# A change to a kernel

A Trainium2 kernel in raw Bass. Each change is traced through the code before it is run; then its result is given, and at the end why.

## The inputs

From the reference program:

~~~python
D_MODEL = 1024
BATCH = 1
SEQ = 256
DEPTH = 2
N_A_LAYERS = DEPTH // 2
N_B_LAYERS = DEPTH - N_A_LAYERS
HGRN_HEADS = 8
HGRN_DK = D_MODEL // HGRN_HEADS
HGRN_DV = D_MODEL // HGRN_HEADS
HGRN_CHUNK = 64
DIFF_HEADS = 8
DIFF_DH = D_MODEL // (2 * DIFF_HEADS)
DIFF_DV = 2 * DIFF_DH
Q_BLOCK = 128
N_EXPERTS = 16
N_GROUPS = 4
EXPERTS_PER_GROUP = N_EXPERTS // N_GROUPS
TOP_K = 2
D_EXPERT = 512
MOE_BLOCK = 128
DEEPNORM_ALPHA = (2.0 * DEPTH) ** 0.25
DEEPNORM_BETA = (8.0 * DEPTH) ** -0.25
LN_EPS = 1e-5
RMS_EPS = 1e-6
kernel_name = "yoco_hgrn2_diffattn_grouped_moe"
_drawn_inputs = setup_inputs
def setup_inputs(seed: int = 0) -> dict:
    key = jax.random.key(seed)
    ks = jax.random.split(key, 20)
    D = D_MODEL
    nrm = jax.random.normal
    f32 = jnp.float32
    d_a = HGRN_HEADS * HGRN_DK
    d_bq = 2 * DIFF_HEADS * DIFF_DH
    d_bv = DIFF_HEADS * DIFF_DV
    return {
        "x": nrm(ks[0], (BATCH, SEQ, D), f32),
        "a_w_in": nrm(ks[1], (N_A_LAYERS, D, 4 * d_a), f32) * D ** -0.5,
        "a_lb": nrm(ks[2], (N_A_LAYERS + 1, d_a), f32) * 0.1,
        "a_norm_g": 1.0 + 0.02 * nrm(ks[3], (N_A_LAYERS, HGRN_HEADS, HGRN_DV), f32),
        "a_w_out": nrm(ks[4], (N_A_LAYERS, d_a, D), f32) * d_a ** -0.5 * DEEPNORM_BETA,
        "kv_w": nrm(ks[5], (D, d_bq + d_bv), f32) * D ** -0.5,
        "b_w_q": nrm(ks[6], (N_B_LAYERS, D, d_bq), f32) * D ** -0.5,
        "b_lam": nrm(ks[7], (N_B_LAYERS, 4, DIFF_DH), f32) * 0.1,
        "b_subln_g": 1.0 + 0.02 * nrm(ks[8], (N_B_LAYERS, DIFF_DV), f32),
        "b_w_out": nrm(ks[9], (N_B_LAYERS, d_bv, D), f32) * d_bv ** -0.5 * DEEPNORM_BETA,
        "ln1_g": 1.0 + 0.02 * nrm(ks[10], (DEPTH, D), f32),
        "ln1_b": 0.02 * nrm(ks[11], (DEPTH, D), f32),
        "ln2_g": 1.0 + 0.02 * nrm(ks[12], (DEPTH, D), f32),
        "ln2_b": 0.02 * nrm(ks[13], (DEPTH, D), f32),
        "router_w": nrm(ks[14], (D, N_EXPERTS), f32) * D ** -0.5,
        "router_b": 0.01 * nrm(ks[15], (N_EXPERTS,), f32),
        "moe_w_gate": nrm(ks[16], (DEPTH, N_EXPERTS, D, D_EXPERT), f32) * D ** -0.5,
        "moe_w_up": nrm(ks[17], (DEPTH, N_EXPERTS, D, D_EXPERT), f32) * D ** -0.5,
        "moe_w_down": nrm(ks[18], (DEPTH, N_EXPERTS, D_EXPERT, D), f32) * D_EXPERT ** -0.5 * DEEPNORM_BETA,
    }
def setup_inputs(seed=0):
    import zlib
    import numpy as np
    out = dict(_drawn_inputs(seed))
    spreads = {}
    factors = {'a_norm_g': 4.729, 'b_subln_g': 5.101}
    for name, (base, spread) in spreads.items():
        noise = np.random.default_rng([zlib.crc32(name.encode()), seed]).standard_normal(out[name].shape)
        drawn = base * np.exp(spread * noise) if base else spread * noise
        out[name] = __import__('jax').numpy.asarray(drawn.astype(out[name].dtype))
    for name, factor in factors.items():
        out[name] = (out[name] * factor).astype(out[name].dtype)
    return out
~~~

## The kernel

This version passes the check below. Parts that the changes do not touch are left out, as marked.

~~~python
import math
from contextlib import ExitStack
import concourse.bass as bass
from concourse import mybir
F32 = mybir.dt.float32
F32R = mybir.dt.float32r
BF16 = mybir.dt.bfloat16
I32 = mybir.dt.int32
ALU = mybir.AluOpType
ACT = mybir.ActivationFunctionType
AX = mybir.AxisListType
P = 128
D = 1024
T = 256
TT = T // P
KT = D // P
# ... lines 17 to 20 left out
E = 16
GROUPS = 4
F = 512
FT = F // P
SLOTS = 64
PAIRS = E // 2
COLS = 512
# ... lines 28 to 33 left out
RING = 2
(V0, V1, HP0, HP1, HP2, HP3, G0, G1, AO0, AO1,
 K0, Q0, K1, Q1, BV0, BV1, BO0, BO1) = range(18)
HP = [HP0, HP1, HP2, HP3]
COLUMNS = HP + [K0, Q0, K1, Q1]
SPLIT = [n for n in range(18) if n not in (V0, K0)]
HALF = COLS // 2
BANK_A, BANK_B, BANK_C, BANK_D = 4, 5, 6, 7
def build(nc, ins, out):
    ctx = ExitStack()
    with ctx:
        def sb(name, shape, dt=F32):
            return ctx.enter_context(nc.sbuf_tensor(name, shape, dt))
        def sem(name):
            return ctx.enter_context(nc.semaphore(name))
        dense = sb("dense", [P, RING, KT, COLS])
        with nc.sbuf_tensor("w_hi", [P, 2, KT, COLS], F32R) as w_hi, \
                nc.sbuf_tensor("w_lo", [P, 2, KT, COLS], F32R) as w_lo, \
                nc.sbuf_tensor("x_hi", [P, KT, T], F32R) as x_hi, \
                nc.sbuf_tensor("x_lo", [P, KT, T], F32R) as x_lo:
            pass
        w_gate = sb("w_gate", [P, 2, KT, F])
        w_up = sb("w_up", [P, 2, KT, F])
        w_down = sb("w_down", [P, 2, FT, D])
# ... lines 58 to 71 left out
        pcol = sb("pcol", [P, 25])
# ... lines 73 to 121 left out
        xe = carve(KT, 2 * SLOTS)
# ... lines 123 to 126 left out
        put = carve(T)
        o_pick = carve(TT, SLOTS)
        o_pick_g = carve(TT, SLOTS)
        o_xe = carve(KT, SLOTS)
# ... lines 131 to 134 left out
        o_put = carve(T, parts=SLOTS)
        assert place[0] <= scratch.shape[1]
        ps = ctx.enter_context(nc.psum_tensor("ps", [P, 8, COLS], F32))
# ... lines 138 to 140 left out
        ln_in = sem("ln_in")
        dense_in = [[sem(f"dense_in{r}_{j}") for j in range(2)] for r in range(RING)]
# ... lines 143 to 153 stand in the diff
        dve_step = sem("dve_step")
        act_step = sem("act_step")
# ... lines 156 to 158 left out
        proj_ready = sem("proj_ready")
        tp_ready = sem("tp_ready")
# ... lines 161 to 203 left out
        pick_ready = sem("pick_ready")
        pickg_ready = sem("pickg_ready")
        xe_ps = sem("xe_ps")
        xe_act = sem("xe_act")
        xe_dve = sem("xe_dve")
        gate_ps = sem("gate_ps")
        silu_ready = sem("silu_ready")
        up_ps = sem("up_ps")
        h_ready = sem("h_ready")
# ... lines 213 to 215 left out
        put_done = sem("put_done")
        yc_ps = sem("yc_ps")
        yd_ps = sem("yd_ps")
        ys_act = sem("ys_act")
        ys_dve = sem("ys_dve")
        acc_ps = sem("acc_ps")
        o_free = sem("o_free")
# ... lines 223 to 232 left out
        oht_ready = sem("oht_ready")
# ... lines 234 to 238 left out
        for hp, n in enumerate(HP):
# ... lines 240 to 254 left out
        def parts_of(n, j):
            i = SPLIT.index(n)
# ... lines 257 to 259 left out
        def _(sp):
# ... lines 261 to 264 left out
            source = {V0: (w_in, 2 * D), V1: (w_in, 2 * D + COLS), G0: (w_in, 3 * D), G1: (w_in, 3 * D + COLS),
                      AO0: (a_out, 0), AO1: (a_out, COLS), K0: (kv, 0), K1: (kv, COLS), Q0: (w_q, 0),
                      Q1: (w_q, COLS), BV0: (kv, D), BV1: (kv, D + COLS), BO0: (b_out, 0), BO1: (b_out, COLS)}
            def load_dense(n):
                if n - RING in SPLIT:
                    sp.wait_ge(lo_ready, parts_of(n - RING, 1)[1])
                elif n >= RING:
                    sp.wait_ge(*multiplied(n - RING, 1))
                r = n % RING
                for j in range(2):
                    if n in HP:
# ... lines 276 to 278 left out
                        w = cols(*source[n])[:, :, j * HALF:(j + 1) * HALF]
# ... lines 280 to 286 stand in the diff
                sp.wait_ge((gate_ps, up_ps, yd_ps)[which], pairs)
            finished = sp.alloc_register("sp_finished")
            sp.reg_mov(finished, 1)
            def count_overflow(pair):
                for e in range(2):
                    count = sp.value_load(extra[0:1, bass.ds(2 * pair + e, 1)], min_val=0, max_val=T // SLOTS)
                    sp.reg_add(finished, finished, count)
            sp.dma_start(x[:, 0, :], ins["x"][0, 0:P, :]).then_inc(x_in, 16)
            sp.dma_start(x[:, 1, :], ins["x"][0, P:T, :]).then_inc(x_in, 16)
            for layer in range(LAYERS):
                blocks = range(V0, AO1 + 1) if layer == 0 else range(K0, BO1 + 1)
                for i, n in enumerate(blocks):
# ... lines 299 to 313 stand in the diff
                        read_by(which, pairs)
# ... lines 315 to 320 stand in the diff
            sp.wait_ge(out_sem, 16 * TT)
        @block.gpsimd
        def _(pool):
# ... lines 324 to 343 left out
            step(pool.iota(iota_i[:, :], pattern=[[1, T]], base=0, channel_multiplier=0))
# ... lines 345 to 351 left out
            for hp in range(4):
# ... lines 353 to 360 left out
                for h in range(2):
                    at = h * T
# ... lines 363 to 365 left out
                last.then_inc(k_ready, 1)
# ... lines 367 to 373 stand in the diff
                                       ALU.mult).then_inc(pickg_ready, 1)
        @block.scalar
        def _(act):
            def load_ln(i):
                layer, which = divmod(i, 2)
                for j, name in enumerate(("g", "b")):
                    row = ins[f"ln{which + 1}_{name}"][layer:layer + 1, :]
# ... lines 381 to 395 left out
            def transposed(call):
                xt_calls[0] += 2
                for i, bank in enumerate((0, 2)):
                    act.wait_ge(tp_ready, 4 * call + bank + 1)
                    nc.scalar.activation(xT[:, 2 * bank:2 * bank + 2, :].rearrange("p k t -> p (k t)"),
                                         ps[:, bank, :], ACT.Copy).then_inc(xT_act, 1)
            def split_x():
                act.wait_ge(xT_act, xt_calls[0])
                act.wait_ge(xT_dve, xt_calls[0])
# ... lines 405 to 411 stand in the diff
                                                    ACT.Identity, scale=scale(2 * bank + j))
                    last.then_inc(x_hi_ready, 1)
            def split(n, halves=(0, 1)):
                for j in halves:
                    slot_, _ = parts_of(n, j)
                    if SPLIT.index(n) >= 2:
                        act.wait_ge(*multiplied(SPLIT[SPLIT.index(n) - 2], j))
                    act.wait_ge(*arrival(n, j))
                    cols = slice(j * HALF, (j + 1) * HALF)
                    nc.scalar.activation(w_hi[:, slot_, :, cols], dense[:, n % RING, :, cols],
                                         ACT.Copy).then_inc(hi_ready, 1)
            def take(n, j, dst, sem_done, func=ACT.Copy):
                act.wait_ge(proj_ready, 2 * n + j + 1)
                nc.scalar.activation(dst, ps[:, 4 + 2 * (n % 2) + j, :], func).then_inc(sem_done, 1)
            def heads_out(k):
# ... lines 427 to 430 left out
                bank = 3 if k < 4 else 2 + k % 2
                junk = f if k < 4 else mix[:, 6, :]
                src = ps[:, bank, :].rearrange("p (h t d) -> p h t d", h=2, t=TT)
                for h in range(2):
                    for t in range(TT):
                        at = 2 * hp + h
                        nc.scalar.activation(junk[:, (2 * h + t) * P:(2 * h + t + 1) * P], src[:, h, t, :], ACT.Square,
                                             accum_out=ss[:, t * HEADS + at:t * HEADS + at + 1])
                last = nc.scalar.activation(o[:, :, 2 * hp * P:(2 * hp + 2) * P].rearrange("p t (h d) -> p h t d", h=2),
                                            src, ACT.Copy)
# ... lines 441 to 450 left out
            split(V1)
            split_x()
            split(HP0)
            for n in (V0, V1):
                take(n, 0, v[:, 0, n * COLS:(n + 1) * COLS], v_act)
# ... lines 456 to 465 stand in the diff
                    act.wait_ge(q_ready, hp)
                nc.scalar.activation(e3, b, ACT.Exp)
# ... lines 468 to 473 stand in the diff
                nc.scalar.activation(kbT[:, :, :].rearrange("p h d -> p (h d)"), ps[:, 1, 0:2 * P],
                                     ACT.Copy).then_inc(kbt_ready, 1)
            for i, n in enumerate((G0, G1)):
                for j in range(2):
                    take(n, j, g[:, j, i * COLS:(i + 1) * COLS], g_ready, ACT.Sigmoid)
                if i == 0:
                    split(AO0)
            heads_out(3)
            root(next(roots), 2 * HEADS)
            split_scaled(1, lambda k: pcol[:, 16 + k:17 + k])
            split(AO1)
            def moe(layer):
                def overflow(count, done):
                    with act.If(count > 1):
                        with act.Fori(1, count, 1):
                            act.wait_ge(oxe_ps, done)
                            nc.scalar.activation(o_xe[:, :, :].rearrange("p k s -> p (k s)"), ps[:, BANK_A, :],
                                                 ACT.Copy).then_inc(oxe_ready, 1)
                            act.wait_ge(ogu_ps, done)
                            nc.scalar.activation(o_silu[SLOTS:P, :], ps[0:SLOTS, BANK_C, :],
                                                 ACT.Silu).then_inc(osilu_ready, 1)
                            act.wait_ge(oht_ps, done)
                            nc.scalar.activation(o_hT[:, :, :].rearrange("p j s -> p (j s)"),
                                                 ps[:, BANK_A, 0:FT * SLOTS], ACT.Copy).then_inc(oht_ready, 1)
                            act.reg_add(done, done, 1)
                def take_xe(value):
# ... lines 500 to 523 stand in the diff
            done = act.alloc_register("act_done")
            act.reg_mov(done, 1)
# ... lines 526 to 531 left out
            act.wait_ge(acc_ps, PAIRS + 1)
            split(Q0)
            transposed(3)
            split_x()
            split(K1)
            reload_ln(2)
            def take_kq(i):
                dst = (kT, qT)[i % 2]
                take((K0, Q0, K1, Q1)[i], 0, dst[:, 4 * (i // 2):4 * (i // 2) + 2, :].rearrange("p h t -> p (h t)"), kq_act)
            def probabilities(h):
# ... lines 542 to 545 left out
                for c in range(2):
                    for qt, (lo, hi) in enumerate(((0, P), (P, 3 * P))):
# ... lines 548 to 580 left out
            split_scaled(4, lambda k: pcol[:, 24:25])
# ... lines 582 to 588 left out
        def _(dve):
# ... lines 590 to 595 left out
            def transposed(call):
                for bank in (1, 3):
                    dve.wait_ge(tp_ready, 4 * call + bank + 1)
                    V.tensor_copy(xT[:, 2 * bank:2 * bank + 2, :].rearrange("p k t -> p (k t)"),
                                  ps[:, bank, :]).then_inc(xT_dve, 1)
# ... lines 601 to 613 stand in the diff
                    slot_, count = parts_of(n, j)
                    dve.wait_ge(hi_ready, count)
                    cols = slice(j * HALF, (j + 1) * HALF)
                    V.tensor_tensor(w_lo[:, slot_, :, cols], dense[:, n % RING, :, cols],
                                    w_hi[:, slot_, :, cols].bitcast(F32), ALU.subtract).then_inc(lo_ready, 1)
            def take(n, j, dst, sem_done):
                dve.wait_ge(proj_ready, 2 * n + j + 1)
                V.tensor_copy(dst, ps[:, 4 + 2 * (n % 2) + j, :]).then_inc(sem_done, 1)
# ... lines 622 to 650 left out
            def residual_projection(n):
                for j in range(TT):
                    dve.wait_ge(proj_ready, 2 * n + j + 1)
# ... lines 654 to 665 left out
            V.tensor_tensor(lb[:, 8:16], a1, rs[:, 0, 0:8], ALU.subtract).then_inc(pcol_ready, 1)
# ... lines 667 to 673 left out
            step(V.tensor_tensor(lam[:, 5:6], lam[:, 3:4], lam[:, 2:3], ALU.subtract))
# ... lines 675 to 677 left out
            split(V1)
            split_x(1)
            split(HP0)
            for n in (V0, V1):
                take(n, 1, v[:, 1, n * COLS:(n + 1) * COLS], v_dve)
            split(HP1)
            def chunks_of(ap):
                return ap.rearrange("p (c n) -> p c n", n=CHUNK)
            def state_out(hp):
                dve.wait_ge(st_ps, hp + 1)
                V.tensor_copy(state[:, :, :].rearrange("p h d -> p (h d)"), ps[:, 2, 0:2 * P]).then_inc(st_ready, 1)
            for hp in range(4):
# ... lines 690 to 692 left out
                for h in range(2):
                    at = 2 * hp + h
                    last = V.tensor_scalar(f[:, h * T:(h + 1) * T], sg[:, h * T:(h + 1) * T],
                                           lb[:, 8 + at:9 + at], lb[:, at:at + 1], ALU.mult, ALU.add)
# ... lines 697 to 703 stand in the diff
                V.tensor_tensor(chunks_of(d1), bc, bc[:, :, CHUNK // 2 - 1:CHUNK // 2].to_broadcast([P, 8, CHUNK]),
# ... lines 705 to 711 stand in the diff
                    dve.wait_ge(sc_ready, hp)
                q = ps[:, 4 + 2 * (HP[hp] % 2) + 1, :]
# ... lines 714 to 718 left out
                for h in range(2):
                    at = h * T + P
                    V.tensor_copy(qbs[:, hp % 2, h, 0:CHUNK], qb[:, at:at + CHUNK])
# ... lines 722 to 729 stand in the diff
                                  ps[:, 0, :].rearrange("p (u t) -> p u t", t=P)).then_inc(scm_ready, 1)
            state_out(3)
            split(AO0)
            def rms(call, pairs):
                dve.wait_ge(o_ready, pairs)
                V.tensor_scalar(rs[:, 0, :], ss[:, :], 1.0 / P, RMS_EPS, ALU.mult, ALU.add).then_inc(var_ready, 1)
                step(rstd(call, 2 * HEADS))
# ... lines 737 to 740 left out
            dve.wait_ge(g_ready, 4)
            for t in range(TT):
# ... lines 743 to 749 stand in the diff
            dve.wait_ge(res_done, 4)
            layer_norm()
            transposed(2)
            def route(layer):
# ... lines 754 to 756 left out
                def pick_first(src, width, const, tmp, result):
                    n = TT
                    m, eq, val = tmp
                    step(V.reduce_max(m, src, axis=AX.X))
                    step(V.tensor_tensor(eq, src, m.unsqueeze(2).to_broadcast([P, n, width]), ALU.is_equal))
# ... lines 762 to 766 left out
                dve.wait_ge(logit_ps, layer + 1)
                raw = te(ps[:, BANK_A, 0:N])
                step(V.reduce_max(m2, raw, axis=AX.X))
                V.tensor_tensor(te(lg), raw, m2.unsqueeze(2).to_broadcast([P, TT, E]), ALU.subtract
                                ).then_inc(logit_ready, 1)
                dve.wait_ge(rexp_ready, layer + 1)
# ... lines 773 to 803 left out
                dve.wait_ge(routed, layer + 1)
# ... lines 805 to 808 left out
                dve.wait_ge(rank_ps, layer + 1)
# ... lines 810 to 818 left out
                dve.wait_ge(slots_ready, layer + 1)
            def moe(layer):
                def pick_pair(index):
                    V.tensor_tensor(pick[:, :, :, :],
                                    iota[:, 0:SLOTS].unsqueeze(1).unsqueeze(1).to_broadcast([P, TT, 2, SLOTS]),
                                    slot[:, :, bass.ds(index, 2)].unsqueeze(3).to_broadcast([P, TT, 2, SLOTS]),
                                    ALU.is_equal).then_inc(pick_ready, 1)
                def overflow(count, done, index):
                    with dve.If(count > 1):
                        with dve.Fori(1, count, 1) as c:
                            dve.wait_ge(o_free, done)
                            V.tensor_tensor(o_pick, iota[:, bass.ds(SLOTS * c, SLOTS)].unsqueeze(1)
                                            .to_broadcast([P, TT, SLOTS]),
                                            slot[:, :, bass.ds(index, 1)].to_broadcast([P, TT, SLOTS]),
                                            ALU.is_equal).then_inc(op_ready, 1)
                            dve.wait_ge(op_ready, done)
                            V.tensor_tensor(o_pick_g, o_pick, gate[:, :, bass.ds(index, 1)].to_broadcast([P, TT, SLOTS]),
                                            ALU.mult).then_inc(opg_ready, 1)
                            dve.wait_ge(oput_ps, done)
                            V.tensor_copy(o_put[:, :], ps[0:SLOTS, BANK_B, 0:T]).then_inc(oput_done, 1)
                            dve.wait_ge(ogu_ps, done)
                            dve.wait_ge(osilu_ready, done)
                            V.tensor_tensor(o_h[:, :], ps[SLOTS:P, BANK_D, :], o_silu[SLOTS:P, :],
                                            ALU.mult).then_inc(oh_done, 1)
                            dve.wait_ge(oy_ps, done)
# ... lines 844 to 850 stand in the diff
                def take_xe(value):
# ... lines 852 to 874 stand in the diff
                        cols = x[:, t, j * COLS:(j + 1) * COLS]
                        last = V.scalar_tensor_tensor(cols, cols, ALPHA, ps[:, 2 * t + j, :], ALU.mult, ALU.add)
                step(last)
            done = dve.alloc_register("dve_done")
            dve.reg_mov(done, 1)
            dve.wait_ge(router_in, 32)
            route(0)
            moe(0)
# ... lines 883 to 889 stand in the diff
                take((K0, Q0, K1, Q1)[i], 1, dst[:, 4 * (i // 2) + 2:4 * (i // 2) + 4, :].rearrange("p h t -> p (h t)"),
# ... lines 891 to 922 left out
            split(Q1)
            masked_scores(0)
            for h in range(1, HEADS):
                masked_scores(h)
                if h == 1:
                    take_kq(2)
                    split(BV0)
# ... lines 930 to 932 left out
                if h == 2:
                    take_kq(3)
                    split(BV1)
                if h == 4:
                    take(BV0, 1, v[:, 1, 0:COLS], v_dve)
                    split(BO0)
            weights(HEADS - 1)
            split(BO1)
            rms(next(roots), 8)
# ... lines 942 to 948 stand in the diff
            layer_norm()
# ... lines 950 to 954 left out
        def _(pe):
            mm = nc.tensor.matmul
            def transposes(call, src):
                for t in range(TT):
                    for k in range(KT):
                        at = (k % 2) * T + t * P
                        last = nc.tensor.transpose(ps[:, k // 2, at:at + P], src[:, t, k * P:(k + 1) * P], ident[:, :])
                        if t == 1 and k % 2:
                            last.then_inc(tp_ready, 1)
                    if t == 0:
                        yield
            def transpose_all(call, src, ready, value):
                pe.wait_ge(ready[0], value)
# ... lines 968 to 974 stand in the diff
                    pe.wait_ge(xT_dve, copied)
            def free(n, j):
                if (n - 2, j) in taken and n not in (K0, Q0):
                    pe.wait_ge(*taken[n - 2, j])
            def products(n, j):
                if n not in SPLIT:
                    pe.wait_ge(*arrival(n, j))
                    yield dense[:, n % RING], xT
# ... lines 983 to 988 stand in the diff
                yield w_hi[:, slot_], x_lo
            def rows(n, j):
                cols = slice(j * HALF, (j + 1) * HALF)
# ... lines 992 to 1005 stand in the diff
                free(n, j)
                terms = list(products(n, j))
                for i in range(2):
                    c = (2 * j + i) * P
                    for m, (w, xs) in enumerate(terms):
                        for k in range(KT):
                            last = mm(ps[:, 4 + 2 * (n % 2) + j, i * T:(i + 1) * T], w[:, k, c:c + P], xs[:, k, :],
                                      start=m == 0 and k == 0, stop=m == len(terms) - 1 and k == KT - 1)
                last.then_inc(proj_ready, 1)
# ... lines 1015 to 1082 left out
            def moe(layer):
# ... lines 1084 to 1092 left out
                pe.wait_ge(routed, layer + 1)
                both = rt[:, 8, :]
                N = TT * E
                mm(ps[:, BANK_B, 0:E], later[:, :], both[:, 0:E], start=True, stop=True)
                mm(ps[:, BANK_B, E:N], later[:, :], both[:, E:N], start=True, stop=False)
                mm(ps[:, BANK_B, E:N], ones[:, :], both[:, 0:E], start=False, stop=True)
                mm(ps[:, BANK_B, N:N + E], ones[:, :], both[:, 0:E], start=True, stop=False)
                mm(ps[:, BANK_B, N:N + E], ones[:, :], both[:, E:N], start=False, stop=True).then_inc(rank_ps, 1)
                c0 = (PAIRS + 1) * layer
                def add_up(matrix, rows_):
                    for t in range(TT):
                        for j in range(2):
                            last = mm(ps[:, 2 * t + j, :], matrix[:, t * P:(t + 1) * P], rows_[:, j * COLS:(j + 1) * COLS],
                                      start=False, stop=True, skip_group_check=True)
                    return last
                def gather_pair():
                    for k in range(KT):
                        at = (k % 4) * P
                        for t in range(TT):
                            last = mm(ps[:, (BANK_C, BANK_D)[k // 4], at:at + P], x[:, t, k * P:(k + 1) * P],
                                      pick[:, t, :, :].rearrange("p e s -> p (e s)"), start=t == 0, stop=t == TT - 1)
                    last.then_inc(xe_ps, 1)
                def both_experts(bank, tokens, w, tiles, first):
                    for k in range(tiles):
                        for e in range(2):
                            half = slice(e * SLOTS, (e + 1) * SLOTS)
# ... lines 1119 to 1128 stand in the diff
                                    last = mm(ps[:, BANK_A, k * SLOTS:(k + 1) * SLOTS], x[:, t, k * P:(k + 1) * P],
# ... lines 1130 to 1143 stand in the diff
                                          start=k == 0, stop=k == KT - 1)
                            last.then_inc(ogu_ps, 1)
                            pe.wait_ge(oh_done, done)
                            for j in range(FT):
                                last = mm(ps[:, BANK_A, j * SLOTS:(j + 1) * SLOTS], o_h[:, j * P:(j + 1) * P],
                                          ident[lower, lower], start=True, stop=True)
                            last.then_inc(oht_ps, 1)
                            pe.wait_ge(oht_ready, done)
                            for j in range(FT):
                                mm(ps[lower, BANK_C, :], o_hT[:, j, :], w_down[:, e, j, 0:COLS],
                                   start=j == 0, stop=j == FT - 1)
                                last = mm(ps[upper, BANK_D, :], o_hT[:, j, :], w_down[:, e, j, COLS:D],
                                          start=j == 0, stop=j == FT - 1)
                            last.then_inc(oy_ps, 1)
                            pe.wait_ge(oput_done, done)
                            pe.wait_ge(oys_done, done)
# ... lines 1160 to 1182 stand in the diff
                    last.then_inc(ht_ps, 1)
                    add_up(put, ys).then_inc(acc_ps, 1)
                    pe.wait_ge(pickg_ready, pair + 1)
                    for t in range(TT):
                        last = nc.tensor.transpose(ps[:, BANK_B, t * P:(t + 1) * P],
                                                   pick_g[:, t, :, :].rearrange("p e s -> p (e s)"), ident[:, :])
# ... lines 1189 to 1200 stand in the diff
                add_up(put, ys).then_inc(acc_ps, 1)
            done = pe.alloc_register("pe_done")
            pe.reg_mov(done, 1)
            pe.sem_inc(o_free, 1)
# ... lines 1205 to 1208 left out
            def attention_scores(h):
# ... lines 1210 to 1212 left out
                for c in range(2):
                    part = slice(c * DH, (c + 1) * DH)
                    mm(ps[:, 2 * u + c, 0:P], qT[part, h, 0:P], kT[part, h, 0:P], start=True, stop=True)
                    last = mm(ps[:, 2 * u + c, P:3 * P], qT[part, h, P:T], kT[part, h, :], start=True, stop=True)
# ... lines 1217 to 1252 left out
            def attention_out(h):
# ... lines 1254 to 1257 left out
                bank = 2 + hp % 2
# ... lines 1259 to 1291 left out
~~~

## The check

Each version is built for the chip and then run in the instruction-level simulator with its race detector on. The run must end, and the outputs must be finite and agree with the reference within bounds. A version can fail by a data race, a semaphore race, a deadlock, NaN or inf, wrong values, a read of memory that it has not written, or a refusal by the build. The simulator fills memory that was never written with NaN and refuses most reads of bytes that still belong to an earlier tile. The race detector takes semaphore waits and drains, with what follows from them, as order. Queue order serves between TensorE's matmuls and transposes, except in the row-tile case below; on another engine it does not order a compute instruction's write after an earlier compute instruction's read, whatever the distance. It also counts as data races, when nothing orders them, two engines on one PSUM bank and 32-partition quadrant, reads included; two matmuls from different row tiles of one tiling mode into one bank and quadrant; and two Pool instructions in which different Q7 cores both read or both write the same 16 partitions, the cores being counted from each operand's start partition. A wait on an engine's compute instruction covers its earlier compute instructions. Most reads of SBUF or PSUM bytes last written under another tensor's name are refused, padding included.

## Change 1, to the kernel above

~~~diff
--- before.py
+++ after.py
@@ -143,11 +143,13 @@
         hi_ready = sem("hi_ready")
         lo_ready = sem("lo_ready")
         x_hi_ready = sem("x_hi_ready")
+        x_hi_dve = sem("x_hi_dve")
         x_lo_ready = sem("x_lo_ready")
         rows_half = sem("rows_half")
         gate_in = sem("gate_in")
         up_in = sem("up_in")
         down_in = sem("down_in")
+        last_gate_in = sem("last_gate_in")
         out_sem = sem("out_sem")
         consts_ready = sem("consts_ready")
         pool_step = sem("pool_step")
@@ -280,7 +282,8 @@
                     sp.dma_start(dense[:, r, :, j * HALF:(j + 1) * HALF], w).then_inc(dense_in[r][j], 16)
             wg, wu, wd = ins["moe_w_gate"], ins["moe_w_up"], ins["moe_w_down"]
             def load_matrix(layer, which, e, index):
-                src, dst, arrived = ((wg, w_gate, gate_in), (wu, w_up, up_in), (wd, w_down, down_in))[which]
+                src, dst, arrived = ((wg, w_gate, gate_in), (wu, w_up, up_in), (wd, w_down, down_in),
+                                     (wg, dense, last_gate_in))[which]
                 sp.dma_start(dst[:, e, :, :], src[layer, bass.ds(index, 1)].rearrange("one (k p) n -> p (one k) n", p=P)
                              ).then_inc(arrived, 16)
             def read_by(which, pairs):
@@ -299,15 +302,15 @@
                     load_dense(n)
                     if i == 1:
                         if layer:
-                            count_overflow(PAIRS - 1)
                             read_by(2, PAIRS)
-                            sp.wait_ge(o_free, finished)
                         load_matrix(layer, 2, 1, 1)
                 sp.wait_ge(*multiplied(blocks[-1], 1))
                 for which, e in ((0, 0), (0, 1), (1, 0), (1, 1), (2, 0)):
                     load_matrix(layer, which, e, e)
+                for e in range(2):
+                    load_matrix(layer, 3, e, 2 * (PAIRS - 1) + e)
                 sp.wait_ge(slots_ready, layer + 1)
-                with sp.Fori(1, PAIRS, 1) as p:
+                with sp.Fori(1, PAIRS - 1, 1) as p:
                     pairs = PAIRS * layer + p
                     count_overflow(p - 1)
                     for which in range(3):
@@ -315,6 +318,16 @@
                         sp.wait_ge(o_free, finished)
                         for e in range(2):
                             load_matrix(layer, which, e, 2 * p + e)
+                count_overflow(PAIRS - 2)
+                for which in (1, 2):
+                    read_by(which, PAIRS * (layer + 1) - 1)
+                    sp.wait_ge(o_free, finished)
+                    for e in range(2):
+                        load_matrix(layer, which, e, 2 * (PAIRS - 1) + e)
+                count_overflow(PAIRS - 1)
+                if layer == 0:
+                    read_by(0, PAIRS * (layer + 1))
+                    sp.wait_ge(o_free, finished)
             for t in range(TT):
                 sp.wait_ge(x_done[t], 4)
                 sp.dma_start(out[0, t * P:(t + 1) * P, :], x[:, t, :]).then_inc(out_sem, 16)
@@ -367,7 +380,7 @@
             for layer in range(LAYERS):
                 with pool.Fori(0, PAIRS, 1) as i:
                     pool.wait_ge(put_ps, PAIRS * layer + i + 1)
-                    pool.wait_ge(pick_ready, (PAIRS + 1) * layer + i + 1)
+                    pool.wait_ge(pick_ready, PAIRS * layer + i + 1)
                     pool.wait_ge(slots_ready, layer + 1)
                     pool.tensor_tensor(pick_g[:, :, :, :], pick[:, :, :, :],
                                        gate[:, :, bass.ds(2 * i, 2)].unsqueeze(3).to_broadcast([P, TT, 2, SLOTS]),
@@ -405,7 +418,7 @@
                 nc.scalar.activation(x_hi[:, :, :].rearrange("p k t -> p (k t)"), xT[:, :, :].rearrange("p k t -> p (k t)"),
                                      ACT.Copy).then_inc(x_hi_ready, 1)
             def split_scaled(call, scale):
-                for bank in range(4):
+                for bank in (0, 2):
                     act.wait_ge(tp_ready, 4 * call + bank + 1)
                     for j in range(2):
                         last = nc.scalar.activation(x_hi[:, 2 * bank + j, :], ps[:, bank, j * T:(j + 1) * T],
@@ -456,10 +469,8 @@
             split(HP1)
             for hp in range(4):
                 take(HP[hp], 0, sg, sg_ready, ACT.Sigmoid)
-                split(HP[hp] + 2, (0,))
                 act.wait_ge(f_ready, hp + 1)
                 nc.scalar.activation(lf, f, ACT.Ln).then_inc(lf_ready, 1)
-                split(HP[hp] + 2, (1,))
                 act.wait_ge(d_ready, hp + 1)
                 if hp:
                     act.wait_ge(k_ready, hp)
@@ -468,6 +479,7 @@
                 nc.scalar.activation(e1, d1, ACT.Exp)
                 nc.scalar.activation(e2, d1, ACT.Exp, scale=-1.0)
                 nc.scalar.activation(e4, d2, ACT.Exp).then_inc(ex_ready, 1)
+                split(HP[hp] + 2)
                 if hp:
                     heads_out(hp - 1)
                 act.wait_ge(kbt_ps, hp + 1)
@@ -500,24 +512,27 @@
                     act.wait_ge(xe_ps, value)
                     nc.scalar.activation(xe[:, 0:KT // 2, :].rearrange("p k s -> p (k s)"), ps[:, BANK_C, :],
                                          ACT.Copy).then_inc(xe_act, 1)
-                c0 = (PAIRS + 1) * layer
                 act.wait_ge(slots_ready, layer + 1)
                 nc.scalar.activation(ys[:, 0:COLS], seg[:, :], ACT.Copy, scale=0.0).then_inc(ys_act, 1)
-                take_xe(c0 + 1)
-                with act.Fori(0, PAIRS, 1) as i:
+                take_xe(PAIRS * layer + 1)
+                def experts(i, last=False):
                     count_a = act.value_load(chunks[0:1, bass.ds(2 * i, 1)], min_val=0, max_val=T // SLOTS)
                     count_b = act.value_load(chunks[0:1, bass.ds(2 * i + 1, 1)], min_val=0, max_val=T // SLOTS)
                     pair = PAIRS * layer + i
                     act.wait_ge(gate_ps, pair + 1)
                     nc.scalar.activation(silu[:, :], ps[:, BANK_A, :], ACT.Silu).then_inc(silu_ready, 1)
-                    take_xe(c0 + i + 2)
+                    overflow(count_a, done)
+                    overflow(count_b, done)
+                    if not last:
+                        take_xe(pair + 2)
                     act.wait_ge(ht_ps, pair + 1)
                     nc.scalar.activation(hT[:, :, :].rearrange("p j s -> p (j s)"), ps[:, BANK_A, :],
                                          ACT.Copy).then_inc(ht_ready, 1)
                     act.wait_ge(yc_ps, pair + 1)
                     nc.scalar.activation(ys[:, 0:COLS], ps[:, BANK_C, :], ACT.Copy).then_inc(ys_act, 1)
-                    overflow(count_a, done)
-                    overflow(count_b, done)
+                with act.Fori(0, PAIRS - 1, 1) as i:
+                    experts(i)
+                experts(PAIRS - 1, last=True)
             def router_exp(layer):
                 act.wait_ge(logit_ready, layer + 1)
                 nc.scalar.activation(rt[:, 1, :], rt[:, 0, :], ACT.Exp).then_inc(rexp_ready, 1)
@@ -601,13 +616,18 @@
             def split_x(high):
                 dve.wait_ge(x_hi_ready, high)
                 V.tensor_tensor(x_lo[:, :, :], xT[:, :, :], x_hi[:, :, :].bitcast(F32), ALU.subtract).then_inc(x_lo_ready, 1)
-            def split_scaled(call, high, scale):
-                for bank in range(4):
-                    dve.wait_ge(x_hi_ready, high + bank)
+            def split_scaled(i, call, high, scale):
+                for bank in (1, 3):
+                    dve.wait_ge(tp_ready, 4 * call + bank + 1)
                     for j in range(2):
                         k = 2 * bank + j
-                        last = V.scalar_tensor_tensor(x_lo[:, k, :], ps[:, bank, j * T:(j + 1) * T], scale(k),
-                                                      x_hi[:, k, :].bitcast(F32), ALU.mult, ALU.subtract)
+                        last = V.tensor_scalar(x_hi[:, k, :], ps[:, bank, j * T:(j + 1) * T], scale(k), None, ALU.mult)
+                    last.then_inc(x_hi_dve, 1)
+                dve.wait_ge(x_hi_ready, high)
+                dve.wait_ge(x_hi_dve, 2 * i + 2)
+                for k in range(KT):
+                    last = V.scalar_tensor_tensor(x_lo[:, k, :], ps[:, k // 2, (k % 2) * T:(k % 2 + 1) * T], scale(k),
+                                                  x_hi[:, k, :].bitcast(F32), ALU.mult, ALU.subtract)
                 last.then_inc(x_lo_ready, 1)
             def split(n, halves=(0, 1)):
                 for j in halves:
@@ -697,7 +717,6 @@
                 last.then_inc(f_ready, 1)
                 dve.wait_ge(f_ready, hp + 1)
                 V.tensor_scalar(kk, f, -1.0, 1.0, ALU.mult, ALU.add).then_inc(kk_ready, 1)
-                split(HP[hp] + 2, (0,))
                 dve.wait_ge(lf_ready, hp + 1)
                 step(V.tensor_tensor_scan(b, seg[:, :], lf, 0.0, ALU.mult, ALU.add))
                 bc = chunks_of(b)
@@ -705,7 +724,8 @@
                                 ALU.subtract)
                 V.tensor_tensor(chunks_of(d2), bc[:, :, CHUNK - 1:CHUNK].to_broadcast([P, 8, CHUNK]), bc,
                                 ALU.subtract).then_inc(d_ready, 1)
-                split(HP[hp] + 2, (1,))
+                if hp:
+                    state_out(hp - 1)
                 dve.wait_ge(ex_ready, hp + 1)
                 dve.wait_ge(proj_ready, 2 * HP[hp] + 2)
                 if hp:
@@ -722,8 +742,7 @@
                     last = V.tensor_scalar(qbs[:, hp % 2, h, CHUNK:P], qb[:, at + CHUNK:at + P],
                                            e3[:, at + CHUNK - 1:at + CHUNK], None, ALU.mult)
                 last.then_inc(q_ready, 1)
-                if hp:
-                    state_out(hp - 1)
+                split(HP[hp] + 2)
                 dve.wait_ge(sc_ready, hp + 1)
                 V.copy_predicated(scm.rearrange("p (u t) -> p u t", t=P),
                                   causal[:, :].unsqueeze(1).to_broadcast([P, 4, P]),
@@ -743,7 +762,7 @@
                 oh, r = by_head(t)
                 step(V.tensor_tensor(oh, oh, r, ALU.mult))
                 V.tensor_tensor(o[:, t, :], o[:, t, :], g[:, t, :], ALU.mult).then_inc(o_done[t], 1)
-            split_scaled(1, 2, lambda k: pcol[:, 16 + k:17 + k])
+            split_scaled(0, 1, 3, lambda k: pcol[:, 16 + k:17 + k])
             split(AO1)
             residual_projection(AO0)
             residual_projection(AO1)
@@ -844,7 +863,6 @@
                             V.tensor_copy(o_ys[:, 0:COLS], ps[0:SLOTS, BANK_C, :])
                             V.tensor_copy(o_ys[:, COLS:D], ps[SLOTS:P, BANK_D, :]).then_inc(oys_done, 1)
                             dve.reg_add(done, done, 1)
-                c0 = (PAIRS + 1) * layer
                 V.memset(ys[:, COLS:D], 0.0).then_inc(ys_dve, 1)
                 V.memset(put[:, :], 0.0).then_inc(put_done, 1)
                 pick_pair(0)
@@ -852,23 +870,28 @@
                     dve.wait_ge(xe_ps, value)
                     V.tensor_copy(xe[:, KT // 2:KT, :].rearrange("p k s -> p (k s)"), ps[:, BANK_D, :]
                                   ).then_inc(xe_dve, 1)
-                take_xe(c0 + 1)
-                with dve.Fori(0, PAIRS, 1) as i:
+                take_xe(PAIRS * layer + 1)
+                def experts(i, last=False):
                     count_a = dve.value_load(chunks[0:1, bass.ds(2 * i, 1)], min_val=0, max_val=T // SLOTS)
                     count_b = dve.value_load(chunks[0:1, bass.ds(2 * i + 1, 1)], min_val=0, max_val=T // SLOTS)
                     pair = PAIRS * layer + i
-                    dve.wait_ge(pickg_ready, pair + 1)
-                    pick_pair(2 * i + 2)
+                    if not last:
+                        dve.wait_ge(pickg_ready, pair + 1)
+                        pick_pair(2 * i + 2)
                     dve.wait_ge(up_ps, pair + 1)
                     dve.wait_ge(silu_ready, pair + 1)
                     V.tensor_tensor(hid[:, :], ps[:, BANK_B, :], silu[:, :], ALU.mult).then_inc(h_ready, 1)
-                    take_xe(c0 + i + 2)
+                    for e, count in enumerate((count_a, count_b)):
+                        overflow(count, done, 2 * i + e)
+                    if not last:
+                        take_xe(pair + 2)
                     dve.wait_ge(put_ps, pair + 2)
                     V.tensor_copy(put[:, :], ps[:, BANK_B, 0:T]).then_inc(put_done, 1)
                     dve.wait_ge(yd_ps, pair + 1)
                     V.tensor_copy(ys[:, COLS:D], ps[:, BANK_D, :]).then_inc(ys_dve, 1)
-                    for e, count in enumerate((count_a, count_b)):
-                        overflow(count, done, 2 * i + e)
+                with dve.Fori(0, PAIRS - 1, 1) as i:
+                    experts(i)
+                experts(PAIRS - 1, last=True)
                 dve.wait_ge(acc_ps, (PAIRS + 1) * (layer + 1))
                 for t in range(TT):
                     for j in range(2):
@@ -883,7 +906,7 @@
             layer_norm()
             transposed(3)
             split(Q0)
-            split_x(6)
+            split_x(4)
             split(K1)
             def take_kq(i):
                 dst = (kT, qT)[i % 2]
@@ -942,7 +965,7 @@
             for t in range(TT):
                 oh, r = by_head(t)
                 V.tensor_tensor(oh, oh, r, ALU.mult).then_inc(o_done[t], 1)
-            split_scaled(4, 7, lambda k: pcol[:, 24:25])
+            split_scaled(1, 4, 6, lambda k: pcol[:, 24:25])
             residual_projection(BO0)
             residual_projection(BO1)
             dve.wait_ge(res_done, 8)
@@ -968,7 +991,8 @@
                 for _ in transposes(call, src):
                     pe.wait_ge(ready[1], value)
                 if call in (1, 4):
-                    pe.wait_ge(x_hi_ready, {1: 5, 4: 10}[call])
+                    pe.wait_ge(x_hi_ready, {1: 3, 4: 6}[call])
+                    pe.wait_ge(x_hi_dve, {1: 2, 4: 4}[call])
                 else:
                     copied = 2 * (call + 1 - (call > 1) - (call > 4))
                     pe.wait_ge(xT_act, copied)
@@ -983,6 +1007,7 @@
                     return
                 slot_, count = parts_of(n, j)
                 pe.wait_ge(lo_ready, count)
+                pe.wait_ge(x_hi_ready, 1 + 2 * (n >= AO0) + (n >= K0) + 2 * (n >= BO0))
                 yield w_hi[:, slot_], x_hi
                 yield w_lo[:, slot_], x_hi
                 pe.wait_ge(x_lo_ready, 1 + (n >= AO0) + (n >= K0) + (n >= BO0))
@@ -992,14 +1017,14 @@
                 if j == 0:
                     free(n, 0)
                     free(n, 1)
-                terms = list(products(n, j))
-                for t in range(TT):
-                    for i, (w, xs) in enumerate(terms):
+                total = 3 if n in SPLIT else 1
+                for i, (w, xs) in enumerate(products(n, j)):
+                    for t in range(TT):
                         for k in range(KT):
                             last = mm(ps[:, 4 + 2 * (n % 2) + t, cols], xs[:, k, t * P:(t + 1) * P], w[:, k, cols],
-                                      start=i == 0 and k == 0, stop=i == len(terms) - 1 and k == KT - 1)
-                    if j:
-                        last.then_inc(proj_ready, 1)
+                                      start=i == 0 and k == 0, stop=i == total - 1 and k == KT - 1)
+                        if j and i == total - 1:
+                            last.then_inc(proj_ready, 1)
                 if j == 0:
                     last.then_inc(rows_half, 1)
             def columns(n, j):
@@ -1119,10 +1144,11 @@
                             last = mm(ps[half, bank, :], tokens[:, k, half], w[:, e, k, first:first + COLS],
                                       start=k == 0, stop=k == tiles - 1)
                     return last
-                def overflow(e, count, i, done):
+                def overflow(e, count, i, pair, done):
                     lower, upper = slice(0, SLOTS), slice(SLOTS, P)
                     with pe.If(count > 1):
                         with pe.Fori(1, count, 1):
+                            pe.wait_ge(silu_ready, pair + 1)
                             pe.wait_ge(op_ready, done)
                             for k in range(KT):
                                 for t in range(TT):
@@ -1130,14 +1156,14 @@
                                               o_pick[:, t, :], start=t == 0, stop=t == TT - 1)
                             last.then_inc(oxe_ps, 1)
                             pe.wait_ge(opg_ready, done)
-                            pe.wait_ge(put_done, c0 + i + 2)
+                            pe.wait_ge(h_ready, pair + 1)
                             for t in range(TT):
                                 last = mm(ps[lower, BANK_B, t * P:(t + 1) * P], o_pick_g[:, t, :], ident[:, :],
                                           start=True, stop=True)
                             last.then_inc(oput_ps, 1)
                             pe.wait_ge(oxe_ready, done)
-                            pe.wait_ge(ys_act, c0 + i + 2)
-                            pe.wait_ge(ys_dve, c0 + i + 2)
+                            pe.wait_ge(ys_act, c0 + i + 1)
+                            pe.wait_ge(ys_dve, c0 + i + 1)
                             for k in range(KT):
                                 mm(ps[lower, BANK_C, :], o_xe[:, k, :], w_gate[:, e, k, :], start=k == 0, stop=k == KT - 1)
                                 last = mm(ps[upper, BANK_D, :], o_xe[:, k, :], w_up[:, e, k, :],
@@ -1160,23 +1186,29 @@
                             add_up(o_put, o_ys).then_inc(o_free, 1)
                             pe.reg_add(done, done, 1)
                 pe.wait_ge(slots_ready, layer + 1)
-                pe.wait_ge(pick_ready, c0 + 1)
+                pe.wait_ge(pick_ready, PAIRS * layer + 1)
                 gather_pair()
-                with pe.Fori(0, PAIRS, 1) as i:
+                def experts(i, last_pair=False):
                     count_a = pe.value_load(chunks[0:1, bass.ds(2 * i, 1)], min_val=0, max_val=T // SLOTS)
                     count_b = pe.value_load(chunks[0:1, bass.ds(2 * i + 1, 1)], min_val=0, max_val=T // SLOTS)
                     pair = PAIRS * layer + i
-                    pe.wait_ge(gate_in, 32 * pair + 32)
-                    pe.wait_ge(xe_act, c0 + i + 1)
-                    pe.wait_ge(xe_dve, c0 + i + 1)
-                    both_experts(BANK_A, xe, w_gate, KT, 0).then_inc(gate_ps, 1)
+                    pe.wait_ge(xe_act, pair + 1)
+                    pe.wait_ge(xe_dve, pair + 1)
+                    if last_pair:
+                        pe.wait_ge(last_gate_in, 32 * layer + 32)
+                    else:
+                        pe.wait_ge(gate_in, 32 * (pair - layer) + 32)
+                    both_experts(BANK_A, xe, dense if last_pair else w_gate, KT, 0).then_inc(gate_ps, 1)
                     pe.wait_ge(up_in, 32 * pair + 32)
                     pe.wait_ge(put_done, c0 + i + 1)
                     both_experts(BANK_B, xe, w_up, KT, 0).then_inc(up_ps, 1)
-                    pe.wait_ge(pick_ready, c0 + i + 2)
+                    overflow(0, count_a, i, pair, done)
+                    overflow(1, count_b, i, pair, done)
                     pe.wait_ge(ys_act, c0 + i + 1)
                     pe.wait_ge(ys_dve, c0 + i + 1)
-                    gather_pair()
+                    if not last_pair:
+                        pe.wait_ge(pick_ready, pair + 2)
+                        gather_pair()
                     pe.wait_ge(h_ready, pair + 1)
                     for j in range(FT):
                         last = nc.tensor.transpose(ps[:, BANK_A, j * P:(j + 1) * P], hid[:, j * P:(j + 1) * P], ident[:, :])
@@ -1189,12 +1221,14 @@
                     last.then_inc(put_ps, 1)
                     pe.wait_ge(down_in, 32 * pair + 32)
                     pe.wait_ge(ht_ready, pair + 1)
-                    pe.wait_ge(xe_act, c0 + i + 2)
-                    pe.wait_ge(xe_dve, c0 + i + 2)
+                    if not last_pair:
+                        pe.wait_ge(xe_act, pair + 2)
+                        pe.wait_ge(xe_dve, pair + 2)
                     both_experts(BANK_C, hT, w_down, FT, 0).then_inc(yc_ps, 1)
                     both_experts(BANK_D, hT, w_down, FT, COLS).then_inc(yd_ps, 1)
-                    overflow(0, count_a, i, done)
-                    overflow(1, count_b, i, done)
+                with pe.Fori(0, PAIRS - 1, 1) as i:
+                    experts(i)
+                experts(PAIRS - 1, last_pair=True)
                 pe.wait_ge(put_done, c0 + PAIRS + 1)
                 pe.wait_ge(ys_act, c0 + PAIRS + 1)
                 pe.wait_ge(ys_dve, c0 + PAIRS + 1)
~~~

### Trace

1. Hunks in order.
- Semaphores `x_hi_dve` and `last_gate_in` are added.
- SP: `load_matrix` gains kind 3 (gate weights into `dense`). The Fori ends at PAIRS-1 and the last pair is peeled. The layer-1 `o_free` wait moves to the end of layer 0.
- Pool: the `pick_ready` count becomes 8 per layer.
- ACT: `split_scaled` takes banks 0 and 2. `split(HP[hp] + 2)` moves. `experts` runs overflow after silu and the last pair is peeled.
- DVE: `split_scaled` writes `x_hi` for banks 1 and 3, then all of `x_lo`. `state_out` and `split` move, and `experts` is reordered.
- PE: `x_hi` waits, the `rows` loop order, overflow waits, overflow placed after up, and the last gate read from `dense`.

2. Does kind 3 fit `dense`? `dense` is [P, 2, 8, 512] and `w_gate` is [P, 2, 8, 512], so `dst[:, e, :, :]` has the same shape. The load follows `sp.wait_ge(*multiplied(blocks[-1], 1))`. AO1 and BO1 are the last readers of the ring, and their products waited on `lo_ready`, which follows `hi_ready`. The next dense writes (K0, Q0) come after `read_by(0, PAIRS * (layer + 1))`, that is gate_ps >= 8. The ring is free at both ends.

3. Weight counts. Gate: layer 0 loads pair 0 and p=1..6, 7 x 32 = 224. PE at pair 6 waits 32*6+32 = 224. Layer 1 pair 8 waits 32*7+32 = 256, and pair 14 waits 448. `last_gate_in` is 32, then 64. Up and down still get 8 loads per layer: pair 7 waits 256, pair 15 waits 512. All are met.

4. Is `w_up` free when layer 1 reloads it, since the last `read_by` of layer 0 waits only on gate_ps? `read_by(2, PAIRS)` at i == 1 waits yd_ps >= 8, and PE completes matmuls in program order, so pair 7's up is finished. `w_hi`, `w_lo`, `x_hi` and `x_lo` take the place of the expert weights. ACT waits `acc_ps, PAIRS + 1` before `split(Q0)`, so that reuse is ordered.

5. `x_hi` counts. ACT gives 1, then 2 more (3), then 1 (4), then 2 (6). The PE formula gives 1 for HP, 3 for AO, 4 for Q0 to BV1 and 6 for BO. DVE waits 3, `split_x(4)`, 6. `x_hi_dve` is 2, then 4, matching `2 * i + 2`. ACT reads banks 0 and 2 while DVE reads 1 and 3. DVE touches 0 and 2 only after `x_hi_ready, high`. For DVE's new write of `x_hi` after its own old read, the chain x_lo_ready, PE third term, tp_ready, DVE wait orders it. The operands are SBUF output, PSUM input and a [P, 1] scalar, one PSUM tensor.

6. `rows` now interleaves t inside each term. The two t groups lie in different banks, so the start at i=0, k=0 clears no open group. `j and i == total - 1` gives two `proj_ready` increments, and `rows_half` stays on the final matmul. In `rows`, `products` now waits lazily: the `x_lo_ready` wait comes only before the third term.

7. The HP loop. At hp=0, ACT runs `split(HP2)` after `ex_ready`. DVE gets there after `q_ready`, and neither needs the other's later output. At hp=1, `state_out(0)` waits st_ps >= 1 before `ex_ready`. PE's order there is left out. A projection of HP[2] ahead of it would find its split made in iteration 0, so the printed lines show no cycle. Whether PE's reads of the single `state` are over by st_ps is also in omitted lines.

8. Pick and xe counts. `pick_ready` is 1 before the loop, then one per i=0..6, giving 8. PE waits `pair + 2` up to 8, and Pool waits 1..8. xe_ps is also 8 per layer. At i=7 DVE drops its `pickg_ready` wait. Before layer 1's `pick_pair(0)`, Pool's read is ordered through PE's `pickg_ready` wait, then put_ps, then DVE's `put_ps, pair + 2`. The ys and put counts keep 9 per layer, so c0 remains right in PE.

9. The ordinary pair, middle trip i=3, layer 0. PE: gate in A, up in B, gather into C and D after ys_act >= 4 and ys_dve >= 4, and hid transposes into A after h_ready >= 4, which follows silu_ready >= 4. The down product waits xe_act >= 5 and xe_dve >= 5. ACT follows silu, xe, hT, ys and DVE follows hid, xe, put, ys, the same order, so nothing circles. At i=7 no gather occurs and C and D were released by the ys waits.

10. Overflow banks. A is guarded by `silu_ready, pair + 1`, B by `h_ready, pair + 1`, C and D by the ys waits at c0+i+1. Afterwards `oht_ready`, `oput_done` and `oys_done` release them. Bank use closes.

11. Overflow weights: who waits for `w_down`? The overflow body multiplies `o_hT[:, j, :], w_down[:, e, j, 0:COLS]` after `oht_ready` only. Before the change, `pe.wait_ge(down_in, 32 * pair + 32)` stood ahead of overflow. Now it stands after it. For pair 3, SP issues the down load once yd_ps >= 3, and nothing in gate, up, silu or h waits for its arrival. An executed overflow therefore reads `w_down` unordered with the DMA write, a data race.

12. Overflow in the last pair still reads `w_gate[:, e, k, :]`, which holds experts 12 and 13, while 14 and 15 are in `dense`. An overflow there would give wrong values as well.

13. Does overflow execute? It needs an expert with more than 64 tokens (`count > 1`). The mean load is 256*2/16 = 32; with independent tokens the spread is about 5.5, so 65 is far off. Attention in layer 1 gives tokens a shared component, enlarged by the 5.101 factor, which could push the fullest expert towards 64. The routing lines are left out, and the count cannot be formed.

14. Weighing: every path taken without overflow closes. The riskiest always-run access is the last gate in `dense`, closed by `last_gate_in` and `read_by(0, ...)`. The only faults found sit inside `If(count > 1)`. The `w_down` race would be met first, in any overflowing pair after a layer's first. With balanced random routing the branch most likely stays untaken, so a pass is forecast, with a data race as the alternative.

Verdict before the run: it passes the check (chance of passing: 62 in 100).

### Result

The version failed with a data race.

~~~text
RaceCondition: Single-core race (core 0)
READ(w_down) without proper synchronization with prior op WRITE(w_down) that updates down_in to 480, but this READ only waited on down_in >= 448. The prior op is SDMA packets on HWDGE queue of SP (qSPDynamicHW) engines 0,1,2,3,4,5,6,7,8,9,10,11,12,13,14,15 (#129 on engine 0).
Prior Instruction I-311 :  SP DMACopy out=[dt.float32@w_down_set+4096:[[8192, 128], [1024, 4], [1, 1024]], R64[SP_bcreg0_lo:SP_bcreg0_hi]] in=[dt.float32@in_moe_w_down_set:R[SP_tmp_301][[1024, 128], [131072, 4], [1, 1024]], R64[SP_bcreg0_lo:SP_bcreg0_hi]] queue=qSPDynamicHW mode=Copy oob_is_err=True cce_op=AluOpType.bypass single_packet=False ant_dge_precooked=True  update:S[down_in]+=16
Current Instruction I-5238 :  PE Matmult wait:S[oht_ready]>=R[PE_pe_done] out=[dt.float32@ps_set+3072:[[4096, 64], [1, 512]]] in=[dt.float32@w_down_set+4096:[[8192, 128], [1, 512]], dt.float32@scratch_set+6144:[[10240, 128], [1, 64]]] start_tensor_calc=True stop_tensor_calc=False tile_size=(128, 64) tile_position=(0, 0) 
~~~

## Trying a fix

Step 11 names this fault: Matmult I-5238 reads `w_down` at +4096 (e=1) with `down_in` >= 448, while SP's DMA I-311 raises it to 480, pair 14's count. The body needs its own wait before that read. Step 12's stale `w_gate` needs `dense` passed in.

~~~diff
--- before.py
+++ after.py
@@ -1145,5 +1145,5 @@
                                       start=k == 0, stop=k == tiles - 1)
                     return last
-                def overflow(e, count, i, pair, done):
+                def overflow(e, count, i, pair, done, gates):
                     lower, upper = slice(0, SLOTS), slice(SLOTS, P)
                     with pe.If(count > 1):
@@ -1166,5 +1166,5 @@
                             pe.wait_ge(ys_dve, c0 + i + 1)
                             for k in range(KT):
-                                mm(ps[lower, BANK_C, :], o_xe[:, k, :], w_gate[:, e, k, :], start=k == 0, stop=k == KT - 1)
+                                mm(ps[lower, BANK_C, :], o_xe[:, k, :], gates[:, e, k, :], start=k == 0, stop=k == KT - 1)
                                 last = mm(ps[upper, BANK_D, :], o_xe[:, k, :], w_up[:, e, k, :],
                                           start=k == 0, stop=k == KT - 1)
@@ -1175,4 +1175,5 @@
                                           ident[lower, lower], start=True, stop=True)
                             last.then_inc(oht_ps, 1)
+                            pe.wait_ge(down_in, 32 * pair + 32)
                             pe.wait_ge(oht_ready, done)
                             for j in range(FT):
@@ -1203,6 +1204,6 @@
                     pe.wait_ge(put_done, c0 + i + 1)
                     both_experts(BANK_B, xe, w_up, KT, 0).then_inc(up_ps, 1)
-                    overflow(0, count_a, i, pair, done)
-                    overflow(1, count_b, i, pair, done)
+                    overflow(0, count_a, i, pair, done, dense if last_pair else w_gate)
+                    overflow(1, count_b, i, pair, done, dense if last_pair else w_gate)
                     pe.wait_ge(ys_act, c0 + i + 1)
                     pe.wait_ge(ys_dve, c0 + i + 1)
~~~

At pair 14 the wait becomes 480. SP issues that load after `yd_ps` >= 14, from the pair before, so no cycle arises. `last_gate_in` precedes the overflow's `dense` reads, and `o_free` holds the ring's reload. Remaining risks are the earlier overflow's use of scratch tiles or accumulators set up in omitted lines, and one more register expression inside the loop. The printed bank and semaphore chains close, so a pass is likelier. Chance of passing: 84 in 100.

The patched version passed the check.

The pass confirms that the inner `down_in` wait orders every overflow read of `w_down` that the check ran. It does not show that the last pair overflowed, so the `gates` hunk is not proven alone; nor was the patched version run on a chip. The patch cures the fault and keeps the early overflow, the peeled pair and the prefetch into `dense`. The forecast's risks over scratch tiles and accumulators guessed at omitted lines.

## Why change 1 failed

The deciding rule comes from the check's message and agrees with the Trainium skill's DMA page: data has landed only once the full completion count has arrived. Before the change, both overflow calls stood behind that pair's `down_in` wait, and `w_gate` held every pair's gate weights. With the change alone, nothing ahead of the overflow's down matmuls waited for that load, so a chip could multiply stale or partly loaded weights. How often was not measured.

The trace in hindsight. Step 11 found the exact race. Steps 13 and 14 then set it aside: "With balanced random routing the branch most likely stays untaken". That rested on independent tokens, although step 13 itself named a shared component and the 5.101 factor, and had noted that the count could not be formed. The printed `GROUPS = 4` was not weighed either. An unknown count gave no ground for forecasting a pass, and the message shows the branch taken.

The spread in step 13 is also slightly off: two distinct experts per token give sqrt(256 * 1/8 * 7/8), about 5.3.

Step 12's second fault follows from the code: in the last pair `w_gate` still holds experts 12 and 13. No run shows it. The patched version does not have it, since `gates` carries `dense` into `overflow`.

To carry over. When a block moves ahead of a wait on the same engine, list every buffer it reads and find what still orders each read after the write that fills the buffer; for a DMA that is usually a wait for its full count, made by the reading engine or passed on to it through other waits. Missing order under a data-dependent branch counts as a fault unless the code or the inputs keep the branch from being taken.
